# A change to a kernel

A Trainium2 kernel in Tile. Each change is traced through the code before it is run; then its result is given, and at the end why.

## The inputs

From the reference program:

~~~python
D_MODEL = 2048
BATCH = 1
SEQ = 256
DEPTH = 2
N_MIXERS = 3
ROPE_THETA = 500000.0
ROPE_FRACTION = 4
Q_BLOCK = 128
NORM_EPS = 1e-6
ADA_CHUNKS = 6
FFN_HIDDEN = -(-8 * D_MODEL // (3 * 256)) * 256
DA_HEADS = D_MODEL // 128
DA_QK_DIM = 64
DA_V_DIM = 2 * DA_QK_DIM
DA_Q_COLS = DA_HEADS * 2 * DA_QK_DIM
DA_IN = 2 * DA_Q_COLS + DA_HEADS * DA_V_DIM
SSD_INNER = 2 * D_MODEL
SSD_HEAD_DIM = 64
SSD_HEADS = SSD_INNER // SSD_HEAD_DIM
SSD_GROUPS = 8
SSD_HPG = SSD_HEADS // SSD_GROUPS
SSD_STATE = 128
SSD_CONV = 4
SSD_CHUNK = 128
SSD_CONV_DIM = SSD_INNER + 2 * SSD_GROUPS * SSD_STATE
SSD_IN = SSD_INNER + SSD_CONV_DIM + SSD_HEADS
SA_HEADS = D_MODEL // 128
SA_KV_HEADS = 4
SA_HEAD_DIM = 128
SA_REP = SA_HEADS // SA_KV_HEADS
IDX_HEADS = 16
IDX_DIM = 64
TOPK_MAX = 256
SA_IN = SA_HEADS * SA_HEAD_DIM + 2 * SA_KV_HEADS * SA_HEAD_DIM + IDX_HEADS * IDX_DIM + IDX_DIM + IDX_HEADS
kernel_name = 'hybrid_diffattn_ssd_dsa_block'
~~~

The reference program's inputs, by name, type and shape:

~~~text
x: float32 [1, 256, 2048]
c: float32 [1, 2048]
positions: int32 [1, 256]
norm1_g: float32 [2, 2048]
norm2_g: float32 [2, 2048]
ada_w: float32 [2, 2048, 12288]
ada_b: float32 [2, 12288]
ffn_w_gate_up: float32 [2, 2048, 11264]
ffn_w_down: float32 [2, 5632, 2048]
da_w_in: float32 [1, 2048, 6144]
da_w_out: float32 [1, 2048, 2048]
da_q_norm_g: float32 [1, 64]
da_k_norm_g: float32 [1, 64]
da_lambda_q1: float32 [1, 64]
da_lambda_k1: float32 [1, 64]
da_lambda_q2: float32 [1, 64]
da_lambda_k2: float32 [1, 64]
da_subln_g: float32 [1, 128]
ssd_w_in: float32 [1, 2048, 10304]
ssd_conv_w: float32 [1, 4, 6144]
ssd_conv_b: float32 [1, 6144]
ssd_dt_bias: float32 [1, 64]
ssd_a_log: float32 [1, 64]
ssd_d_skip: float32 [1, 64]
ssd_norm_g: float32 [1, 4096]
ssd_w_out: float32 [1, 4096, 2048]
sa_w_in: float32 [0, 2048, 4176]
sa_w_out: float32 [0, 2048, 2048]
sa_q_norm_g: float32 [0, 128]
sa_k_norm_g: float32 [0, 128]
sa_idx_k_norm_g: float32 [0, 64]
~~~

## The kernel

This version passes the check below. Parts that the changes do not touch are left out, as marked.

~~~python
import math
from collections import deque
from contextlib import ExitStack
import concourse.bass as bass
import concourse.tile as tile
from concourse import mybir
from concourse.bass_isa import ReduceOp
from concourse.masks import make_identity
from concourse._compat import with_exitstack
F32 = mybir.dt.float32
F32R = mybir.dt.float32r
BF16 = mybir.dt.bfloat16
I32 = mybir.dt.int32
AF = mybir.ActivationFunctionType
ALU = mybir.AluOpType
AX = mybir.AxisListType
PSUM = bass.MemoryType.PSUM
D = 2048
T = 256
F = 5632
EPS = 1e-6
NEG = -1.0e30
INV_FREQ = [1.0, 0.1939227432012558, 0.03760603070259094, 0.007292664609849453,
            0.0014142135623842478, 0.00027424818836152554, 5.3182957344688475e-05,
            1.0313385246263351e-05]
LAMBDA_INIT = 0.8 - 0.6 * math.exp(-0.3 * 0)
RAW_BUFS = 7
W_BUFS = 4
RIPE = 1
PACE = 2
N_EARLY = 6
EPI = 2
METER = 2000.0
def two_pi_parts():
    r = 2.0 * math.pi
    c1 = math.floor(r * 512.0) / 512.0
    r -= c1
    c2 = math.floor(r * 2.0 ** 21) / 2.0 ** 21
    r -= c2
    c3 = math.floor(r * 2.0 ** 33) / 2.0 ** 33
    return c1, c2, c3, r - c3
@with_exitstack
def block_kernel(ctx: ExitStack, tc: tile.TileContext, x, c, positions, norm1_g, norm2_g, ada_w, ada_b,
# ... lines 44 to 49 left out
        def __init__(self, engine, key, cost):
            self.engine, self.key, self.cost = engine, key, cost
        def __getattr__(self, name):
            fn = getattr(self.engine, name)
            def issue(dst, *a, **k):
                load[self.key] += self.cost(dst, a, k)
                return fn(dst, *a, **k)
            return issue
    def columns(ap):
        n = 1
        for d in ap.shape[1:]:
            n *= d
        return n
    pe = Metered(pe, "pe", lambda d, a, k: columns(d) * (0.42 if a and a[0].dtype == F32R else 0.84) + 3)
    dve = Metered(dve, "dve", lambda d, a, k: columns(d) * 1.04 + 65)
    const = ctx.enter_context(tc.tile_pool(name="const", bufs=1))
    rawp = ctx.enter_context(tc.tile_pool(name="rawp", bufs=RAW_BUFS))
    wp = ctx.enter_context(tc.tile_pool(name="wp", bufs=W_BUFS))
    actp = ctx.enter_context(tc.tile_pool(name="actp", bufs=8))
    rowp = ctx.enter_context(tc.tile_pool(name="rowp", bufs=1))
    t2 = ctx.enter_context(tc.tile_pool(name="t2", bufs=4))
    sm = ctx.enter_context(tc.tile_pool(name="sm", bufs=16))
    psum = ctx.enter_context(tc.tile_pool(name="psum", bufs=4, space=PSUM))
    ctx.enter_context(tc.manual_schedule())
    def bank(tag):
        return psum.tile([128, 512], F32, tag=tag, name=tag, bufs={"mm": 4, "wk": 3, "po": 1}[tag])
    def tmp(name="tmp"):
        return t2.tile([128, 512], F32, tag="t2", name=name)
    def small(n, name="sm"):
        return sm.tile([128, 8], F32, tag="sm", name=name)[:, :n]
    def bcast(ap1, n):
        return bass.AP(tensor=ap1.tensor, offset=ap1.offset, ap=[[0, 128], [1, n]])
# ... lines 82 to 87 left out
    ada = {"rate": 0.0, "acc": 0.0}
    free = {"wk": 3, "po": 1, "epi": EPI, "e0": 3, "e1": 1, "on": 1}
    def take(what, n=1):
        while free[what] < n:
            yield
        free[what] -= n
    def give(what, n=1):
        free[what] += n
# ... lines 96 to 98 left out
    def step_all():
        for g in list(active):
            if next(g, StopIteration) is StopIteration:
                active.remove(g)
        gap["n"] -= 1
        if pending and gap["n"] <= 0 and pending[0][0]():
            _, g, n = pending.popleft()
            gap["n"] = n
            if next(g, StopIteration) is not StopIteration:
                active.append(g)
    def room():
        if not ada.get("metered"):
            return True
        if max(load["dve"] + 1200.0 * len(ripe), load["dma"]) > load["pe"] + ada["metered"]:
            return False
        return True
    def tick():
        while ripe and ripe[0][0] <= 0:
            ripe.popleft()[1]()
        for r in ripe:
            r[0] -= 1
        ada["acc"] = min(ada["acc"] + ada["rate"], 4.0)
        for k in ("dve", "dma"):
            load[k] = max(load[k], load["pe"] - 4000.0)
        while ada["acc"] >= 1.0 and jobs and room():
            jobs.popleft()()
            ada["acc"] -= 1.0
# ... lines 126 to 128 left out
    def flush_jobs():
        while jobs or ripe:
            while ripe:
                ripe.popleft()[1]()
            if jobs:
                jobs.popleft()()
    def flush_steps():
        while active or pending:
            step_all()
    def step_until(gen):
        while gen in active:
            step_all()
    def pop():
        kind, fn = fifo.popleft()
        if kind == "c":
            fn()
            return
        if waiting["u"] <= 1:
            low_parts()
        done = fn()
        waiting[kind] -= 1 if done is None else done
        if kind == "u":
            tick()
    def flush():
        low_parts()
        while fifo:
            pop()
    def call(fn):
        fifo.append(("c", fn))
    def split_unit(w, row, col, n, p=wp):
        raw = rawp.tile([128, 2, 512], F32, tag="raw", name="raw")
        load["dma"] += 1460.0
        sp.dma_start(raw[:, :, :n], w[row:row + 256, col:col + n].rearrange("(a p) n -> p a n", p=128))
        wh = p.tile([128, 2, 512], F32R, tag="wh", name="wh", bufs=W_BUFS)
        wl = p.tile([128, 2, 512], F32R, tag="wl", name="wl", bufs=W_BUFS)
        act.copy(wh[:, :, :n], raw[:, :, :n])
        low_parts()
        lagging.append(lambda: dve.tensor_tensor(wl[:, :, :n], raw[:, :, :n], wh[:, :, :n].bitcast(F32),
                                                 op=ALU.subtract))
        return wh, wl
    def low_parts():
        while lagging:
            lagging.pop(0)()
    def push_unit(w, row, col, n, mm):
        while waiting["u"] >= limit["u"]:
            pop()
        u = split_unit(w, row, col, n)
        waiting["u"] += 1
        fifo.append(("u", lambda: mm(u)))
    def push_raw(w, row, col, fn):
        while waiting["a"] >= limit["a"]:
            pop()
        raw = rawp.tile([128, 2, 512], F32, tag="raw", name="raw")
        load["dma"] += 1460.0
        sp.dma_start(raw, w[row:row + 256, col:col + 512].rearrange("(a p) n -> p a n", p=128))
        waiting["a"] += 1
        fifo.append(("a", lambda: fn(raw)))
    def products(ps, hl, half, w, n, first, last):
        h, l = hl
        wh, wl = w
        for a in range(2):
            k = 2 * half + a
            pe.matmul(ps[:, :n], h[:, k, :], wh[:, a, :n], start=first and a == 0, stop=False)
            pe.matmul(ps[:, :n], h[:, k, :], wl[:, a, :n], start=False, stop=False)
            pe.matmul(ps[:, :n], l[:, k, :], wh[:, a, :n], start=False, stop=last and a == 1)
    class Banks:
        def __init__(self, tags=("mm", "mm")):
            self.tags = tags
            self.b = None
        def __call__(self):
            if self.b is None:
                self.b = [bank(t) for t in self.tags]
            return self.b
    tail = []
    def push_k4(bk, hq, w, row, col, n, first, last, keep=False):
        def run(u, half):
            def block(b):
                products(bk()[b], hq()[b], half, u, n, first and half == 0, last and half == 1)
            if keep:
                tail.append(block)
                return 0
            for b in range(2):
                block(b)
            return 1
        for half in range(2):
            push_unit(w, row + half * 256, col, n, lambda u, half=half: run(u, half))
    def split_act(src):
        h = actp.tile([128, 4, 128], F32R, tag="ah", name="ah")
        l = actp.tile([128, 4, 128], F32R, tag="al", name="al")
        act.copy(h, src)
        dve.tensor_tensor(l, src, h.bitcast(F32), op=ALU.subtract)
        return h, l
    ident = const.tile([128, 128], F32, name="ident")
    make_identity(nc, ident)
    class Columns:
        def __init__(self, groups):
            self.groups = groups
            self.st = rawp.tile([128, 8, 128], F32, tag="raw", name="stage")
            for i, (_, aps) in enumerate(groups):
                r = 0
                for a in aps:
                    pool.dma_start(self.st[r:r + a.shape[0], i, :], a)
                    r += a.shape[0]
        def finish(self, i):
            t = self.groups[i][0]
            n = t.shape[1]
            ps = bank("wk")
            pe.transpose(ps[:, :n], self.st[:n, i, :], ident[:n, :n])
            dve.tensor_copy(t, ps[:, :n])
    gcols = const.tile([128, 65], F32, name="gcols")
    bias_cols = [const.tile([128, 64], F32, name=f"bias{l}") for l in range(2)]
    bias_rows = ada_b.rearrange("l (v k p) -> l v k p", v=6, p=128)
    crows = rowp.tile([16, 128], F32, tag="acc", name="crows", bufs=2)
# ... lines 242 to 247 left out
    ps = bank("wk")
    pe.transpose(ps[:, :16], crows, ident[:16, :16])
    cT = const.tile([128, 16], F32, name="cT")
    act.activation(cT, ps[:, :16], AF.Silu)
    xt = [const.tile([128, D], F32, name=f"x_{b}") for b in range(2)]
    xq = [[xt[b][:, q * 512:(q + 1) * 512] for q in range(4)] for b in range(2)]
    ones = const.tile([128, 1], F32, name="ones")
    pool.memset(ones, 1.0)
    neghalf = const.tile([128, 16], F32, name="neghalf")
    pool.memset(neghalf, -0.5)
    c32 = const.tile([128, 1], F32, name="c32")
# ... lines 259 to 262 left out
    subc = const.tile([128, 1], F32, name="subc")
    def rstd_of(ss, n, count, name):
        v = small(n, name)
        pool.tensor_scalar(v, ss, 1.0 / count, EPS, op0=ALU.mult, op1=ALU.add)
        pool.tensor_tensor(v, v, neghalf[:, :n], op=ALU.pow)
        return v
    ssq = [[const.tile([128, 4], F32, name=f"ssq_{l}_{b}") for b in range(2)] for l in range(2)]
    def square_sum(src, dst):
        j = tmp("junk")
        act.activation(j, src, AF.Square, accum_out=dst)
    mods = {}
    def ada_job(layer, vec, finish, gate=False):
        st = {}
        last = 16 if gate else 15
        def unit(hf, k):
            def run():
                col = vec * D + hf * 1024
                raw = rawp.tile([128, 2, 512], F32, tag="raw", name="raw")
                rv = raw.rearrange("p a n -> p (a n)")
                load["dma"] += 1460.0
                if k == 16:
                    sp.dma_start(rv, bcast(ada_b[layer, col:col + 1024], 1024))
                else:
                    sp.dma_start(rv, ada_w[layer, k * 128:(k + 1) * 128, col:col + 1024])
                def use():
                    if k == 0:
                        st["acc"] = rowp.tile([128, 1024], F32, tag="acc", name="acc", bufs=2)
                        dve.tensor_scalar(st["acc"], rv, cT[:, 0:1], None, op0=ALU.mult)
                    else:
                        acc = st["acc"]
                        dve.scalar_tensor_tensor(acc, rv, 1.0 / 128.0 if k == 16 else cT[:, k:k + 1], acc,
                                                 op0=ALU.mult, op1=ALU.add)
                    if k == last:
                        acc = st["acc"]
                        ripe.append([1, lambda: finish(acc, hf)])
                ripe.append([RIPE, use])
            return run
        for hf in range(2):
            for k in range(last + 1):
                jobs.append(unit(hf, k))
    def to_cols(acc, finish):
        def steps():
            yield from take("wk")
            ps = bank("wk")
            for k in range(8):
                pe.matmul(ps[:, k:k + 1], acc[:, k * 128:(k + 1) * 128], ones, start=True, stop=True)
            yield
            finish(ps[:, :8])
            give("wk")
        active.append(steps())
    def fin_shift(key, bias):
        t = mods["T", key] = const.tile([128, 16], F32, name=f"sh{key}")
        def f(acc, hf):
            sl = slice(8 * hf, 8 * hf + 8)
            to_cols(acc, lambda ps: dve.tensor_tensor(t[:, sl], ps, bias[:, sl], op=ALU.add))
        return f
    def fin_scale(key, bias, g):
        t = mods["S", key] = const.tile([128, 16], F32, name=f"sc{key}")
        def f(acc, hf):
            sl = slice(8 * hf, 8 * hf + 8)
            def finish(ps):
                dve.tensor_tensor(t[:, sl], ps, bias[:, sl], op=ALU.add)
                dve.scalar_tensor_tensor(t[:, sl], t[:, sl], 1.0, g[:, sl], op0=ALU.add, op1=ALU.mult)
            to_cols(acc, finish)
        return f
    def fin_gate(key):
        def f(acc, hf):
            if hf == 0:
                mods["G", key] = rowp.tile([128, D], F32, tag="gate", name="gate")
            for i in range(2):
                o = hf * 1024 + i * 512
                pool.partition_all_reduce(mods["G", key][:, o:o + 512], acc[:, i * 512:(i + 1) * 512], 128,
                                          ReduceOp.add)
        return f
    class Norm:
        def __init__(self, par, S, Tm):
            self.par, self.S, self.Tm = par, S, Tm
            self.ps, self.r = {}, {}
            self.h = {q: [None, None] for q in range(4)}
        def rstd(self, b):
            s = small(1, "ssum")
            dve.tensor_reduce(s, ssq[self.par][b], axis=AX.X, op=ALU.add)
            self.r[b] = rstd_of(s, 1, D, "rstd")
        def start(self, b, q, tag="wk", on_dve=False):
            xn = tmp("xn")
            if on_dve:
                dve.tensor_scalar(xn, xq[b][q], self.r[b], None, op0=ALU.mult)
            else:
                act.mul(xn, xq[b][q], self.r[b])
            self.transposes(b, q, xn, tag)
        def transposes(self, b, q, xn, tag="wk"):
            ps = bank(tag)
            for i in range(4):
                pe.transpose(ps[:, i * 128:(i + 1) * 128], xn[:, i * 128:(i + 1) * 128], ident)
            self.ps[b, q] = ps
        def finish(self, b, q, on_act=False):
            ps = self.ps.pop((b, q))
            hm = tmp("hm")
            hm3 = hm.rearrange("p (k t) -> p k t", k=4)
            if on_act:
                h = actp.tile([128, 4, 128], F32R, tag="ah", name="ah")
                l = actp.tile([128, 4, 128], F32R, tag="al", name="al")
                for i in range(4):
                    k = 4 * q + i
                    act.activation(h[:, i, :], ps[:, i * 128:(i + 1) * 128], AF.Identity,
                                   bias=self.Tm[:, k:k + 1], scale=self.S[:, k:k + 1])
            for i in range(4):
                k = 4 * q + i
                dve.tensor_scalar(hm[:, i * 128:(i + 1) * 128], ps[:, i * 128:(i + 1) * 128],
                                  self.S[:, k:k + 1], self.Tm[:, k:k + 1], op0=ALU.mult, op1=ALU.add)
            if on_act:
                dve.tensor_tensor(l, hm3, h.bitcast(F32), op=ALU.subtract)
                self.h[q][b] = (h, l)
            else:
                self.h[q][b] = split_act(hm3)
        def push(self, w, col, n, bk, after=None):
            for q in range(4):
                push_k4(bk, lambda q=q: self.h[q], w, q * 512, col, n, q == 0, q == 3)
                if after and q == 1:
                    call(after)
    def cross(resid, norm, w, col, n, bk, xp, leave):
        xs = [split_unit(w, u * 256, col, n, xp) for u in range(4)]
        def first(b, q):
            for i in range(2):
                products(bk()[b], norm.h[q][b], i, xs[2 * q + i], n, q == 0 and i == 0, False)
        flush()
        for t in tail:
            t(0)
        resid(0)
        norm.rstd(0)
        for t in tail:
            t(1)
        waiting["u"] -= len(tail)
        tail.clear()
        norm.start(0, 0, on_dve=True)
        norm.start(0, 1)
        norm.finish(0, 0, True)
        first(0, 0)
        resid(1)
        norm.rstd(1)
        norm.finish(0, 1)
        norm.start(1, 0, on_dve=True)
        first(0, 1)
        norm.start(1, 1, "po")
        norm.finish(1, 0, True)
        norm.finish(1, 1)
        norm.start(0, 2)
        first(1, 0)
        first(1, 1)
        norm.start(1, 2)
        leave()
        for q in (2, 3):
            for b in range(2):
                norm.finish(b, q)
            if q == 2:
                norm.start(0, 3)
                norm.start(1, 3, "po")
            push_k4(bk, lambda q=q: norm.h[q], w, q * 512, col, n, False, q == 3)
    def residual(ps, b, ch, gate, par, final=False):
        t = tmp("res")
        dve.tensor_tensor(t, ps, gate[:, ch * 512:(ch + 1) * 512], op=ALU.mult)
        dve.tensor_tensor(xq[b][ch], xq[b][ch], t, op=ALU.add)
        if final:
            sp.dma_start(out[0, b * 128:(b + 1) * 128, ch * 512:(ch + 1) * 512], xq[b][ch])
        else:
            square_sum(xq[b][ch], ssq[par][b][:, ch:ch + 1])
    def residuals(bk, ch, key, par, final=False, blocks=(0, 1)):
        for b in blocks:
            residual(bk()[b], b, ch, mods["G", key], par, final)
    ph = ExitStack()
    dc = ph.enter_context(tc.tile_pool(name="dc", bufs=1))
    op_ = ph.enter_context(tc.tile_pool(name="op", bufs=8))
    pha = ExitStack()
    dp = pha.enter_context(tc.tile_pool(name="dp", bufs=1))
    cT32 = dp.tile([128, 512], F32, tag="on", name="cT32", bufs=1).rearrange("p (k m) -> p k m", m=32)
    dve.tensor_copy(cT32, cT[:, :, None].to_broadcast([128, 16, 32]))
    posi = dc.tile([128, 2], I32, name="posi")
    pool.dma_start(posi, positions.rearrange("o (b t) -> t (o b)", t=128))
    gbs, gcol = {}, {}
    for nm, g in (("q", q_g), ("k", k_g)):
        gbs[nm] = dc.tile([128, 16], F32, name=f"gb{nm}")
        pool.dma_start(gbs[nm], bcast(g[0], 16))
        gcol[nm] = dc.tile([128, 1], F32, name=f"gc{nm}")
        for cc in range(2):
            pool.dma_start(gcol[nm][64 * cc:64 * cc + 64, :], g[0].rearrange("(d o) -> d o", o=1))
    lv = cols0.st[:, 4:6, :].rearrange("p a (i d) -> p (a i) d", d=64)
    for i, v in enumerate((lq1, lk1, lq2, lk2)):
        pool.dma_start(lv[:, i, :], bcast(v[0], 64))
    ls = dc.tile([128, 2], F32, name="ls")
    def rotary_tables():
        posf = dc.tile([128, 2], F32, name="posf")
        dve.tensor_copy(posf, posi)
        ang = dc.tile([128, 2, 8], F32, name="ang")
        for i in range(8):
            dve.tensor_scalar(ang[:, :, i], posf, INV_FREQ[i], None, op0=ALU.mult)
        lm = tmp("lm")[:, :128].rearrange("p (i d) -> p i d", i=2)
        dve.tensor_tensor(lm, lv[:, 0:4:2, :], lv[:, 1:4:2, :], op=ALU.mult)
        dve.tensor_reduce(ls, lm, axis=AX.X, op=ALU.add)
# ... lines 461 to 463 left out
        for name, off in (("sin", 0.0), ("cos", 0.25)):
            t = dc.tile([128, 2, 8], F32, name=name)
            kk = dc.tile([128, 2, 8], F32, name=name + "k")
            kh = dc.tile([128, 2, 8], F32, name=name + "h")
# ... lines 468 to 471 left out
            dve.tensor_scalar(kh, kh, -1.5 * 2.0 ** 35, None, op0=ALU.add)
            dve.tensor_tensor(kk, kk, kh, op=ALU.subtract)
            yield
            src = ang
# ... lines 476 to 490 left out
        yield
        dve.tensor_tensor(nlam, ls[:, 1:2], ls[:, 0:1], op=ALU.subtract)
        dve.tensor_scalar(nlam, nlam, -LAMBDA_INIT, None, op0=ALU.add)
        for nm, sc in (("q", 0.125), ("k", 1.0)):
            gb, gc = gbs[nm], gcol[nm]
            A = dc.tile([128, 2, 16], F32, name=f"A{nm}")
            Bt = dc.tile([128, 2, 16], F32, name=f"B{nm}")
# ... lines 498 to 511 left out
    nlam = dc.tile([128, 1], F32, name="nlam")
    negm = dc.tile([128, 128], BF16, name="negm")
# ... lines 514 to 516 left out
    identb = dc.tile([128, 128], BF16, name="identb")
    dve.tensor_copy(identb, ident)
    S0 = const.tile([128, 16], F32, name="S0")
    T0 = const.tile([128, 16], F32, name="T0")
    norm_a = Norm(0, S0, T0)
    hT = norm_a.h
    def push_mods(q, item):
        sl = slice(4 * q, 4 * q + 4)
        for vec in range(2):
            st = {}
            def use(raw, u, st=st, vec=vec):
                if u == 0:
                    st["ps"] = bank(("po", "wk")[vec])
                for a in range(2):
                    k = 2 * u + a
                    g = k % 4
                    pe.matmul(st["ps"][32 * g:32 * g + 32, :], cT32[:, k, :], raw[:, a, :], start=(k < 4),
                              stop=(k >= 12), tile_position=(0, 32 * g), skip_group_check=True)
                if u == 7:
                    st["sb"] = tmp("adasb")
                    act.copy(st["sb"], st["ps"])
            def finish(st=st, vec=vec):
                ps2 = bank("wk")
                for i in range(4):
                    pe.matmul(ps2[:, i:i + 1], st["sb"][:, i * 128:(i + 1) * 128], c32, start=True, stop=True)
                t = S0 if vec else T0
                dve.tensor_tensor(t[:, sl], ps2[:, :4], b_cols[0, vec][:, sl], op=ALU.add)
                if vec:
                    dve.scalar_tensor_tensor(t[:, sl], t[:, sl], 1.0, n1c[0][:, sl], op0=ALU.add, op1=ALU.mult)
            for u in range(8):
                item(8 * vec + u)
                push_raw(ada_w[0], u * 256, vec * D + q * 512, lambda raw, u=u, use=use: use(raw, u))
                if u == 2 and vec == 1:
                    call(shift_finish)
                if u == 5 and vec == 1:
                    call(lambda: [norm_a.transposes(b, q, xns[b, q]) for b in range(2)])
            if vec == 0:
                shift_finish = finish
        return finish
    oT = [[] for _ in range(4)]
    wi = da_in[0]
# ... lines 558 to 561 left out
    def epilogue(nm, dst, n, src):
# ... lines 563 to 582 left out
        for b in range(2):
            rt = dp.tile([128, 8, 16], F32, tag="rt", name="rt", bufs=2)
# ... lines 585 to 595 left out
        for b in range(2):
# ... lines 597 to 601 left out
            act.activation(dst[:, :, b * 128:(b + 1) * 128], ps.rearrange("p (h t) -> p h t", h=4),
                           AF.Copy, scale=gcol[nm])
            give("wk")
        give("epi")
        ready[n] = dst
    def complete(n, src, in_psum):
        hg, i = keys[n]
        nm = ("q", "k", "v")[i]
        def ahead():
            return hg >= 2 and (begun, ended)[i == 2][hg - 2] < 3
        if in_psum:
            while ahead():
                step_all()
            if i < 2:
                tiles = []
                for b in range(2):
                    t = dp.tile([128, 512], F32, tag="qn", name="qn", bufs=2)
                    act.copy(t, src[b])
                    tiles.append(t)
                src = tiles
        def steps(src=src):
            while ahead():
                yield
            if i == 2:
                v = dp.tile([128, 2, 512], F32, tag="v", name="v", bufs=2)
                for b in range(2):
                    act.copy(v[:, b, :], src[b])
                ready[n] = v
            else:
                dst = dp.tile([128, 4, 256], F32, tag=f"{nm}T", name=f"{nm}T", bufs=2)
                yield from epilogue(nm, dst, n, src)
# ... lines 633 to 638 left out
    def attend(hg, qb, heads):
# ... lines 640 to 645 left out
        for i, h in enumerate(heads):
            for cc in range(2):
                r = slice(64 * cc, 64 * cc + 64)
                o = s3[cc][:, i, :]
                pe.matmul(o, qT[r, h, qb * 128:(qb + 1) * 128], kT[r, h, :nk], start=True, stop=False)
                pe.matmul(o[:, nk - 128:], identb, negm, start=False, stop=True)
        yield from take("e0")
        yield from take("e1")
# ... lines 654 to 658 left out
        for cc in range(2):
            m, n = mx[:, 4 * cc:4 * cc + nh], sums[:, 4 * cc:4 * cc + nh]
            dve.tensor_reduce(m, s3[cc], axis=AX.X, op=ALU.max, negate=True)
            ex = dp.tile([128, 512], F32, tag=f"e{cc}", name=f"e{cc}", bufs=(3, 1)[cc])
            ex = ex.rearrange("p (h k) -> p h k", h=nh)
            for i in range(nh):
                act.activation(ex[:, i, :], s3[cc][:, i, :], AF.Exp, bias=m[:, i:i + 1], accum_out=n[:, i:i + 1])
            e.append(ex)
        give("wk", 2)
# ... lines 668 to 680 left out
        ps = bank("wk")
# ... lines 682 to 686 left out
        a = e[0]
        act.copy(a, p3)
        give("wk")
        yield
# ... lines 691 to 693 left out
        if heads[0] == 0:
            yield from take("po")
            pos[hg, qb] = bank("po")
        while (hg, qb) not in pos:
            yield
        po = pos[hg, qb]
        for i, h in enumerate(heads):
            for kb in range(qb + 1):
                pe.matmul(po[:, h * 128:(h + 1) * 128], a[:, i, kb * 128:(kb + 1) * 128],
                          v[:, kb, h * 128:(h + 1) * 128], start=(kb == 0), stop=(kb == qb))
        give("e0")
# ... lines 705 to 711 left out
        for h in range(4):
            hs = slice(h * 128, (h + 1) * 128)
            act.activation(sq[:, hs], po[:, hs], AF.Square, accum_out=ss[:, h:h + 1])
        on = dp.tile([128, 512], F32, tag="on", name="on", bufs=1)
        act.copy(on, po)
        give("po")
        yield
        pool.tensor_tensor(ss, ss, r0, op=ALU.mult)
# ... lines 720 to 728 left out
        ps = bank("wk")
# ... lines 730 to 734 left out
        oh = op_.tile([128, 4, 128], F32R, tag="oh", name="oh")
        ol = op_.tile([128, 4, 128], F32R, tag="ol", name="ol")
        act.activation(oh, ps3, AF.Copy, scale=subc)
        dve.scalar_tensor_tensor(ol, ps3, subc, oh.bitcast(F32), op0=ALU.mult, op1=ALU.subtract)
        give("wk")
        oT[hg].append((oh, ol))
    for hg in range(4):
        for qb, heads in ((0, (0, 1, 2, 3)), (1, (0, 1)), (1, (2, 3))):
            pending.append((lambda hg=hg: index[hg, 0] in ready and index[hg, 1] in ready,
                            attend(hg, qb, heads), PACE))
    def push_early(n, q, half):
# ... lines 746 to 749 left out
        def run(u):
            for b in range(2):
                products(bk()[b], hT[q][b], half, u, 512, half == 0, half == 1)
        push_unit(wi, q * 512 + half * 256, i * D + hg * 512, 512, run)
        if half == 1:
            def collect():
                if q == 0:
                    tg = ("oh", "ol")[n % 2]
                    part[n] = [op_.tile([128, 4, 128], F32, tag=tg, name=f"part{tg}")
                               .rearrange("p a n -> p (a n)") for b in range(2)]
                for b in range(2):
                    if q == 0:
                        act.copy(part[n][b], bk()[b])
                    else:
                        dve.tensor_tensor(part[n][b], part[n][b], bk()[b], op=ALU.add)
                if q == 3:
                    complete(n, part[n], False)
            call(collect)
    ada_job(0, 3, fin_shift("f0", b_cols[0, 3]))
    ada_job(0, 4, fin_scale("f0", b_cols[0, 4], n2c[0]))
    ada_job(0, 2, fin_gate("m0"), gate=True)
    xns = {}
    e0s = [dp.tile([128, 512], F32, tag="e0", name="e0", bufs=3) for b in range(2)]
    e1s = [dp.tile([128, 512], F32, tag=t, name=t, bufs=n) for t, n in (("e0", 3), ("e1", 1))]
    vs = dp.tile([128, 2, 512], F32, tag="v", name="v", bufs=2)
    vs = [vs[:, b, :] for b in range(2)]
    def first_item(i):
# ... lines 777 to 779 left out
        elif i == 7:
            def small_columns():
                for k in range(3):
                    cols0.finish(k)
                dve.tensor_scalar(subc, gcols[:, 64:65], 1.0 - LAMBDA_INIT, None, op0=ALU.mult)
            call(small_columns)
        elif i in (6, 9):
            b = i // 9
            def squares():
                for q in range(4):
                    square_sum(xq[b][q], ssq[0][b][:, q:q + 1])
                norm_a.rstd(b)
            call(squares)
        elif i == 11:
            def normed():
                for q in range(4):
                    for b in range(2):
                        t = xns[b, q] = (tmp("xn") if q == 0 else (e0s, e1s, vs)[q - 1][b])
                        act.mul(t, xq[b][q], norm_a.r[b])
            call(normed)
    LAG = 7
# ... lines 801 to 803 left out
    def item(i, q):
        if q == 0:
            first_item(i)
            return
        if i == (1 if q == 1 else 2):
            call(scale_finish[q - 1])
        if i == (2 if q == 1 else 4):
            call(lambda: [norm_a.finish(b, q - 1) for b in range(2)])
        p = 16 * (q - 1) + i
        if p == 3:
            flush()
        if p == 4 or i == LAG and q > 1:
            todo.extend((n, q - 1, half) for n in range(n_early) for half in range(2))
            span[:] = p, 16 * q + LAG - 1
        while todo and len(todo) * (span[1] - span[0]) > 2 * n_early * (span[1] - p):
            push_early(*todo.popleft())
    for q in range(4):
        if q == 1:
            call(lambda: active.append(rotary_tables()))
            call(lambda: ada.update(rate=2.0, metered=METER))
        scale_finish[q] = push_mods(q, lambda i, q=q: item(i, q))
    call(scale_finish[3])
    call(lambda: [norm_a.finish(b, 3) for b in range(2)])
    while todo:
        push_early(*todo.popleft())
    call(lambda: ada.update(rate=2.0))
    for n in range(n_early):
        for half in range(2):
            push_early(n, 3, half)
    for n in range(n_early, 12):
        hg, i = keys[n]
        bk = Banks()
        norm_a.push(wi, i * D + hg * 512, 512, bk)
        call(lambda n=n, bk=bk: complete(n, bk(), True))
    wo = da_out[0]
    bks = [Banks(t) for t in (("mm", "mm"), ("mm", "mm"), ("wk", "wk"), ("wk", "po"))]
    for ch in (0, 1):
        for g in range(3):
            push_k4(bks[ch], lambda g=g: oT[g], wo, g * 512, ch * 512, 512, g == 0, False)
    call(flush_steps)
    for ch in (0, 1):
        push_k4(bks[ch], lambda: oT[3], wo, 3 * 512, ch * 512, 512, False, True)
    for ch in (2, 3):
        for g in range(4):
            push_k4(bks[ch], lambda g=g: oT[g], wo, g * 512, ch * 512, 512, g == 0, g == 3, ch == 3 and g >= 2)
            if (ch, g) == (2, 2):
                call(flush_jobs)
            if g == 3 and ch == 2 or ch == 3 and g < 2:
                call(lambda i=(0, 1, 2)[(g + 1) % 4]: residuals(bks[i], i, "m0", 1))
    pha.close()
    phx = ExitStack()
    xp = phx.enter_context(tc.tile_pool(name="xp0", bufs=1))
    def leave_da():
        phx.close()
        ph.close()
    def dump(end):
        flush()
        for b in range(2):
            for t in tail:
                t(b)
            end["resid"](b)
        end["leave"]()
        for b in range(2):
            sp.dma_start(out[0, b * 128:(b + 1) * 128, :], xt[b])
    end = {"resid": lambda b: residuals(bks[3], 3, "m0", 1, blocks=(b,)), "xp": xp, "leave": leave_da}
    if upto == "da":
        dump(end)
        return
    def ffn(layer, end, first_jobs, final):
        key = f"f{layer}"
        st = {}
        top, low = ExitStack(), ExitStack()
        wgu, wdn = ffn_gu[layer], ffn_dn[layer]
        norm = Norm(1, mods["S", key], mods["T", key])
        def enter():
            end["leave"]()
            if layer == 0:
                ssd_consts()
            st["low"] = low.enter_context(tc.tile_pool(name=f"low{layer}", bufs=1))
            st["top"] = top.enter_context(tc.tile_pool(name=f"top{layer}", bufs=1))
            first_jobs()
            ada.update(rate=len(jobs) / 164, metered=0)
        aT = []
        def gate_done(bk, sg):
            for b in range(2):
                s = tmp("sg")
                act.activation(s, bk()[b], AF.Silu)
                sg.append(s)
        def up_done(j, bk, sg):
            for b in range(2):
                dve.tensor_tensor(sg[b], sg[b], bk()[b], op=ALU.mult)
            def rest():
                yield
                at = []
                for b in range(2):
                    ps = bank("wk")
                    for i in range(4):
                        pe.transpose(ps[:, i * 128:(i + 1) * 128], sg[b][:, i * 128:(i + 1) * 128], ident)
                    t = st["top" if j < 6 else "low"].tile([128, 4, 128], F32, name=f"aT_{j}_{b}")
                    act.copy(t, ps.rearrange("p (k t) -> p k t", k=4))
                    at.append(t)
                aT.append(at)
            active.append(rest())
        hl = {}
        def split(j):
            hl[j] = [split_act(aT[j][b]) for b in range(2)]
        for j in range(11):
            sg = []
            bk = Banks()
            if j == 0:
                cross(end["resid"], norm, wgu, 0, 512, bk, end["xp"], enter)
            else:
                norm.push(wgu, j * 512, 512, bk)
            call(lambda bk=bk, sg=sg: gate_done(bk, sg))
            bk = Banks()
            norm.push(wgu, F + j * 512, 512, bk, (lambda: split(0)) if j == 10 else None)
            call(lambda j=j, bk=bk, sg=sg: up_done(j, bk, sg))
            if layer == 0 and j in (2, 4):
                call(ssd_load if j == 2 else ssd_finish)
        nxt = {}
        def down():
            flush_jobs()
            ada_job(layer, 5, fin_gate(key), gate=True)
            ada["rate"] = 34 / 72
        def free_top():
            top.close()
            if not final:
                phx = ExitStack()
                nxt["xp"] = phx.enter_context(tc.tile_pool(name=f"xp{layer + 1}", bufs=1))
                nxt["leave"] = lambda: (phx.close(), low.close())
        call(down)
        bks = [Banks(t) for t in (("mm", "mm"), ("mm", "mm"), ("wk", "wk"), ("wk", "po"))]
        order = [(j, ch) for j in range(9) for ch in range(4)]
        order += [(j, ch) for j in (9, 10) for ch in range(3)] + [(9, 3), (10, 3)]
        for j, ch in order:
            if (j, ch) == (0, 2):
                call(flush_steps)
            push_k4(bks[ch], lambda j=j: hl[j], wdn, j * 512, ch * 512, 512, j == 0, j == 10, j >= 9 and ch == 3)
            if ch == 0 and j < 10:
                call(lambda j=j: split(j + 1))
            if (j, ch) == (6, 0):
                call(free_top)
            if j == 10 and ch < 3:
                if ch == 0:
                    call(flush_jobs)
                call(lambda ch=ch: residuals(bks[ch], ch, key, 0, final))
        nxt["resid"] = lambda b: residuals(bks[3], 3, key, 0, final, blocks=(b,))
        if final:
            flush()
# ... lines 953 to 958 left out
    H = {}
    def ssd_consts():
        const2 = ctx.enter_context(tc.tile_pool(name="const2", bufs=1))
        for nm, n in (("cw0", 96), ("cw1", 96), ("cb", 80), ("dsk", 64), ("aneg", 64), ("dtb", 64)):
            H[nm] = const2.tile([128, n], F32, name=nm)
    def ssd_load():
        cwv = conv_w[0].rearrange("w (k p) -> (w k) p", p=128)
        H["cols"] = Columns([(H["cw0"], [cwv[0:96]]), (H["cw1"], [cwv[96:192]]),
                             (H["cb"], [conv_b[0].rearrange("(k p) -> k p", p=128),
                                        ssd_ng[0].rearrange("(k p) -> k p", p=128)])])
        for nm, v in (("dsk", d_skip), ("aneg", a_log), ("dtb", dt_bias)):
            act.dma_start(H[nm], bcast(v[0], 64))
    def ssd_finish():
        for i in range(3):
            H["cols"].finish(i)
        act.activation(H["aneg"], H["aneg"], AF.Exp)
        dve.tensor_scalar(H["aneg"], H["aneg"], -1.0, None, op0=ALU.mult)
    def jobs0():
        ada_job(1, 0, fin_shift("m1", b_cols[1, 0]))
        ada_job(1, 1, fin_scale("m1", b_cols[1, 1], n1c[1]))
        ada_job(1, 3, fin_shift("f1", b_cols[1, 3]))
    end = ffn(0, end, jobs0, False)
    if upto == "ffn0":
        dump(end)
        return
    ph, phd, phb = ExitStack(), ExitStack(), ExitStack()
    S = {}
    norm = Norm(0, mods["S", "m1"], mods["T", "m1"])
    acd = tc.dram_tile([64, 256], F32, name="acd")
    ada_f1 = fin_scale("f1", b_cols[1, 4], n2c[1])
    def enter():
        end["leave"]()
        sc_ = ph.enter_context(tc.tile_pool(name="sc", bufs=1))
        for g in range(8):
            S["yT", g] = sc_.tile([128, 2, 4, 128], F32, name=f"yT{g}")
        sd = phd.enter_context(tc.tile_pool(name="sd", bufs=1))
        S["cb"] = sd.tile([128, 8, 384], F32, name="cb")
        for nm in ("dt", "acum"):
            S[nm] = sd.tile([128, 2, 64], F32, name=nm)
        for nm in ("toend", "eac1"):
            S[nm] = sd.tile([128, 64], F32, name=nm)
        bp = S["bp"] = phb.enter_context(tc.tile_pool(name="bp", bufs=1))
        S["all1"] = bp.tile([128, 128], F32, name="all1")
        pool.memset(S["all1"], 1.0)
        tri = S["tri"] = bp.tile([128, 128], F32, name="tri")
# ... lines 1004 to 1006 left out
        S["bc"] = bp.tile([128, 16, 256], F32, name="bc")
        ada_job(1, 4, ada_f1)
        ada_job(1, 2, fin_gate("m1"), gate=True)
        ada["rate"] = len(jobs) / 180
    def tap(j, ct):
        t = H[f"cw{j // 2}"]
        i = (j % 2) * 48 + ct
        return t[:, i:i + 1]
    def conv(ps, dst, ct):
        act.activation(dst, ps, AF.Identity, bias=H["cb"][:, ct:ct + 1], scale=tap(3, ct))
        for j in range(3):
            s = 3 - j
            dve.scalar_tensor_tensor(dst[:, s:], ps[:, :256 - s], tap(j, ct), dst[:, s:],
                                     op0=ALU.mult, op1=ALU.add)
    def conv_tiles(banks, n, dst, cts):
        for b in range(2):
            act.copy(dst[:, :, b * 128:(b + 1) * 128], banks[b][:, :n * 128].rearrange("p (k c) -> p k c", k=n))
        yield
        for p in range(0, n, 2):
# ... lines 1026 to 1036 left out
    def start(gen):
        if next(gen, StopIteration) is not StopIteration:
            active.append(gen)
        return gen
    def step_sizes(ps):
        bp, dt, acum = S["bp"], S["dt"], S["acum"]
        xr, e, z, z2, s = [bp.tile([128, 2, 64], F32, name=f"dt_{i}") for i in range(5)]
# ... lines 1044 to 1063 left out
        ps = bank("wk")
        for b in range(2):
            pe.matmul(ps[:, b * 64:(b + 1) * 64], S["tri"], z[:, b, :], start=True, stop=True)
        pe.matmul(ps[:, 128:192], S["all1"], z[:, 0, :], start=True, stop=True)
        dve.tensor_copy(acum, ps[:, 0:128].rearrange("p (b h) -> p b h", b=2))
        dve.tensor_tensor(S["toend"], ps[:, 128:192], acum[:, 0, :], op=ALU.subtract)
        yield
        act.activation(S["toend"], S["toend"], AF.Exp)
        act.activation(S["eac1"], acum[:, 1, :], AF.Exp)
        ps = bank("wk")
        for b in range(2):
            pe.transpose(ps[0:64, b * 128:(b + 1) * 128], acum[:, b, :], ident)
        at = bp.tile([64, 256], F32, name="at")
# ... lines 1077 to 1079 left out
    def state_products():
        bc, cb, tri = S["bc"], S["cb"], S["tri"]
        for g in range(8):
            ps = bank("wk")
            pe.matmul(ps[:, 0:256], bc[:, g, 0:128], bc[:, 8 + g, :], start=True, stop=True)
            pe.matmul(ps[:, 256:384], bc[:, g, 128:256], bc[:, 8 + g, 128:256], start=True, stop=True)
            dve.tensor_tensor(cb[:, g, 0:128], ps[:, 0:128], tri, op=ALU.mult)
            act.copy(cb[:, g, 128:256], ps[:, 128:256])
            dve.tensor_tensor(cb[:, g, 256:384], ps[:, 256:384], tri, op=ALU.mult)
            if g % 2:
                yield
    def hb(ap):
        return ap[:, :, None].to_broadcast([128, 8, 64])
    def h3(ap):
        return ap.rearrange("p (h d) -> p h d", d=64)
    def x_steps(g, banks):
        gp, h0 = S["gp"], 8 * g
        xc = gp.tile([128, 4, 256], F32, tag="xc", name="xc")
        yield from conv_tiles(banks, 4, xc, 4 * g)
        while g and yg[g - 1] in active:
            yield
        xdt = S["xdt", g] = gp.tile([128, 2, 512], F32, tag="xdt", name="xdt")
        xsd = S["xsd", g] = gp.tile([128, 2, 512], F32, tag="xsd", name="xsd")
# ... lines 1103 to 1109 left out
    def load_decay(g):
        abc = S["abc", g] = S["gp"].tile([128, 8, 256], F32, tag="abc", name="abc")
        sp.dma_start(abc, bass.AP(tensor=acd.tensor, offset=acd.offset + 8 * g * 256,
                                  ap=[[0, 128], [256, 8], [1, 256]]))
    def y_steps(g, sz):
# ... lines 1115 to 1117 left out
        for b in range(2):
            for h in range(8):
                act.activation(dec[b][:, h, :], dec[b][:, h, :], AF.Relu, bias=acum[:, b, h0 + h:h0 + h + 1],
                               scale=-1.0)
            yield
        act.activation(dec[0], dec[0], AF.Exp, scale=-1.0)
        yield
        xdt, xsd = S["xdt", g], S["xsd", g]
        act.activation(dec[1], dec[1], AF.Exp, scale=-1.0)
        def masked(b):
            cbd = cb[:, g, 0:128] if b == 0 else cb[:, g, 256:384]
            dve.tensor_tensor(dec[b], dec[b], cbd[:, None, :].to_broadcast([128, 8, 128]), op=ALU.mult)
        def intra(b):
            py = bank("wk")
            for h in range(8):
                pe.matmul(py[:, h * 64:(h + 1) * 64], dec[b][:, h, :], xdt[:, b, h * 64:(h + 1) * 64],
                          start=True, stop=True)
            return py
        masked(0)
# ... lines 1137 to 1140 left out
        py = intra(0)
# ... lines 1142 to 1144 left out
        pi = bank("wk")
        pe.matmul(pi, cb[:, g, 128:256], xe, start=True, stop=True)
        dve.tensor_tensor(y[0], py, y[0], op=ALU.add)
        dve.tensor_tensor(y[0], y[0], sz[:, 0, :], op=ALU.mult)
        S["free", g] = True
        yield
        ss = [small(1, "yss") for _ in range(2)]
# ... lines 1152 to 1189 left out
                def then():
                    yield from last
                    yield from state_products()
# ... lines 1193 to 1196 left out
    for g in range(8):
        bk = Banks()
        norm.push(wi, 4096 + g * 512, 512, bk)
        def take_x(g=g, bk=bk):
            if g == 0:
                flush_steps()
                phb.close()
                S["gp"] = phb.enter_context(tc.tile_pool(name="gp", bufs=1))
            else:
                step_until(xg[g - 1])
                while ("free", g - 1) not in S:
                    step_all()
            load_decay(g)
            xg[g] = start(x_steps(g, bk()))
# ... lines 1211 to 1213 left out
        def take_z(g=g, bk=bk):
            step_until(xg[g])
            if g:
                step_until(yg[g - 1])
            sz = S["gp"].tile([128, 2, 512], F32, tag="sz", name="sz")
            for b in range(2):
                act.activation(sz[:, b, :], bk()[b], AF.Silu)
            yg[g] = start(y_steps(g, sz))
# ... lines 1222 to 1224 left out
    def split(cp, g):
        if g == 7 and cp == 0:
            flush_steps()
        hl[cp, g] = [split_act(S["yT", g][:, b]) for b in range(2)]
    nxt = {}
    def free_work():
        phb.close()
        phd.close()
        phx = ExitStack()
        nxt["xp"] = phx.enter_context(tc.tile_pool(name="xp_s", bufs=1))
        nxt["leave"] = lambda: (phx.close(), ph.close())
    order = [(g, ch) for g in range(8) for ch in (0, 1)] + [(g, ch) for g in range(6) for ch in (2, 3)]
    order += [(6, 2), (7, 2), (6, 3), (7, 3)]
    bks = [Banks(t) for t in (("mm", "mm"), ("mm", "mm"), ("wk", "wk"), ("wk", "po"))]
    seen = []
    for g, ch in order:
# ... lines 1241 to 1246 left out
    for g, ch in order:
# ... lines 1248 to 1253 left out
        push_k4(bks[ch], lambda cp=cp, g=g: hl[cp, g], wo, g * 512, ch * 512, 512, g == 0, g == 7, g >= 6 and ch == 3)
# ... lines 1255 to 1264 left out
_INS = ['x', 'c', 'positions', 'norm1_g', 'norm2_g', 'ada_w', 'ada_b', 'ffn_w_gate_up', 'ffn_w_down',
# ... lines 1266 to 1268 left out
def kernel(**inputs):
# ... lines 1270 to 1274 left out
    for name in _INS:
        a = _np.ascontiguousarray(inputs[name])
        arrays[f"in_{name}"] = a
        args.append(nc.dram_tensor(f"in_{name}", a.shape, mybir.dt.from_np(a.dtype), kind="ExternalInput").ap())
    o = nc.dram_tensor("out_0", (1, T, D), F32, kind="ExternalOutput").ap()
# ... lines 1280 to 1284 left out
~~~

## The check

Each version is built for the chip and then run in the instruction-level simulator with its race detector on. The run must end, and the outputs must be finite and agree with the reference within bounds. A version can fail by a data race, a semaphore race, a deadlock, NaN or inf, wrong values, a read of memory that it has not written, or a refusal by the build. The simulator fills memory that was never written with NaN and refuses most reads of bytes that still belong to an earlier tile. Tile gives a tile its slot at its first write; tiles of one tag take their slots in the order in which the code first writes them, while other ready work may be reordered; a deadlock over slots is found when the kernel is built.

## Change 1, to the kernel above

~~~diff
--- before.py
+++ after.py
@@ -343,13 +343,13 @@
             s = small(1, "ssum")
             dve.tensor_reduce(s, ssq[self.par][b], axis=AX.X, op=ALU.add)
             self.r[b] = rstd_of(s, 1, D, "rstd")
-        def start(self, b, q, tag="wk", on_dve=False):
+        def scaled(self, b, q, on_dve=False):
             xn = tmp("xn")
             if on_dve:
                 dve.tensor_scalar(xn, xq[b][q], self.r[b], None, op0=ALU.mult)
             else:
                 act.mul(xn, xq[b][q], self.r[b])
-            self.transposes(b, q, xn, tag)
+            return xn
         def transposes(self, b, q, xn, tag="wk"):
             ps = bank(tag)
             for i in range(4):
@@ -358,23 +358,25 @@
         def finish(self, b, q, on_act=False):
             ps = self.ps.pop((b, q))
             hm = tmp("hm")
+            h = actp.tile([128, 4, 128], F32R, tag="ah", name="ah")
+            l = actp.tile([128, 4, 128], F32R, tag="al", name="al")
             hm3 = hm.rearrange("p (k t) -> p k t", k=4)
-            if on_act:
-                h = actp.tile([128, 4, 128], F32R, tag="ah", name="ah")
-                l = actp.tile([128, 4, 128], F32R, tag="al", name="al")
-                for i in range(4):
+            for a in range(2):
+                for i in (2 * a, 2 * a + 1):
                     k = 4 * q + i
-                    act.activation(h[:, i, :], ps[:, i * 128:(i + 1) * 128], AF.Identity,
-                                   bias=self.Tm[:, k:k + 1], scale=self.S[:, k:k + 1])
-            for i in range(4):
-                k = 4 * q + i
-                dve.tensor_scalar(hm[:, i * 128:(i + 1) * 128], ps[:, i * 128:(i + 1) * 128],
-                                  self.S[:, k:k + 1], self.Tm[:, k:k + 1], op0=ALU.mult, op1=ALU.add)
-            if on_act:
-                dve.tensor_tensor(l, hm3, h.bitcast(F32), op=ALU.subtract)
-                self.h[q][b] = (h, l)
-            else:
-                self.h[q][b] = split_act(hm3)
+                    o, p = hm3[:, i, :], ps[:, i * 128:(i + 1) * 128]
+                    if on_act:
+                        act.activation(o, p, AF.Identity, bias=self.Tm[:, k:k + 1], scale=self.S[:, k:k + 1])
+                    else:
+                        dve.tensor_scalar(o, p, self.S[:, k:k + 1], self.Tm[:, k:k + 1],
+                                          op0=ALU.mult, op1=ALU.add)
+            for a in range(2):
+                k2 = slice(2 * a, 2 * a + 2)
+                act.copy(h[:, k2, :], hm3[:, k2, :])
+            for a in range(2):
+                k2 = slice(2 * a, 2 * a + 2)
+                dve.tensor_tensor(l[:, k2, :], hm3[:, k2, :], h[:, k2, :].bitcast(F32), op=ALU.subtract)
+            self.h[q][b] = (h, l)
         def push(self, w, col, n, bk, after=None):
             for q in range(4):
                 push_k4(bk, lambda q=q: self.h[q], w, q * 512, col, n, q == 0, q == 3)
@@ -394,30 +396,35 @@
             t(1)
         waiting["u"] -= len(tail)
         tail.clear()
-        norm.start(0, 0, on_dve=True)
-        norm.start(0, 1)
-        norm.finish(0, 0, True)
-        first(0, 0)
+        norm.transposes(0, 0, norm.scaled(0, 0, True))
+        norm.transposes(0, 1, norm.scaled(0, 1))
+        norm.finish(0, 0)
+        xn02 = norm.scaled(0, 2)
         resid(1)
         norm.rstd(1)
-        norm.finish(0, 1)
-        norm.start(1, 0, on_dve=True)
+        first(0, 0)
+        norm.finish(0, 1, True)
+        norm.transposes(1, 0, norm.scaled(1, 0, True))
         first(0, 1)
-        norm.start(1, 1, "po")
-        norm.finish(1, 0, True)
-        norm.finish(1, 1)
-        norm.start(0, 2)
+        norm.transposes(1, 1, norm.scaled(1, 1), "po")
+        norm.finish(1, 0)
+        norm.transposes(0, 2, xn02)
+        xn12 = norm.scaled(1, 2)
+        norm.finish(1, 1, True)
         first(1, 0)
+        norm.finish(0, 2)
+        norm.transposes(1, 2, xn12)
         first(1, 1)
-        norm.start(1, 2)
         leave()
+        norm.transposes(0, 3, norm.scaled(0, 3))
+        norm.transposes(1, 3, norm.scaled(1, 3), "po")
+        norm.finish(1, 2, True)
         for q in (2, 3):
-            for b in range(2):
-                norm.finish(b, q)
-            if q == 2:
-                norm.start(0, 3)
-                norm.start(1, 3, "po")
+            if q == 3:
+                norm.finish(0, 3)
+                norm.finish(1, 3, True)
             push_k4(bk, lambda q=q: norm.h[q], w, q * 512, col, n, False, q == 3)
+            low_parts()
     def residual(ps, b, ch, gate, par, final=False):
         t = tmp("res")
         dve.tensor_tensor(t, ps, gate[:, ch * 512:(ch + 1) * 512], op=ALU.mult)
@@ -846,10 +853,10 @@
     for ch in (2, 3):
         for g in range(4):
             push_k4(bks[ch], lambda g=g: oT[g], wo, g * 512, ch * 512, 512, g == 0, g == 3, ch == 3 and g >= 2)
-            if (ch, g) == (2, 2):
+            if (ch, g) == (2, 1):
                 call(flush_jobs)
-            if g == 3 and ch == 2 or ch == 3 and g < 2:
-                call(lambda i=(0, 1, 2)[(g + 1) % 4]: residuals(bks[i], i, "m0", 1))
+            if (ch, g) in ((2, 2), (2, 3), (3, 0)):
+                call(lambda i={2: 0, 3: 1, 0: 2}[g]: residuals(bks[i], i, "m0", 1))
     pha.close()
     phx = ExitStack()
     xp = phx.enter_context(tc.tile_pool(name="xp0", bufs=1))
~~~

### Trace

1. Hunks in diff order.
 - `start` becomes `scaled`, which returns `xn` (tag `t2`, 4 slots); callers now issue `transposes` themselves.
 - `finish` writes all of `hm` on ACT or on DVE, then `act.copy` into `h` by halves, then DVE subtracts into `l`. Tags `ah`, `al`, `t2`.
 - `cross` gets a new order over tags `wk` (3 banks), `po` (1) and `t2`, plus `low_parts()` after each push.
 - In attention's output projection, `flush_jobs` moves from (2,2) to (2,1), and the residuals for 0, 1, 2 move to (2,2), (2,3), (3,0).

2. Values in `finish`. `hm3` is `[128,4,128]` and `o = hm3[:, i, :]` is `[128,128]`, matching the slice of `ps`. The loop over a=0,1 with i in (0,1),(2,3) covers all four blocks. ACT's Identity gives scale*in+bias with `[128,1]` pointers, the same expression as the DVE form. `h` is the rounded copy of `hm3` and `l = hm3 - h`, as `split_act` computes. Halves `0:2` and `2:4` cover both tiles, and `self.h[q][b] = (h, l)` is set on both paths. Formerly `on_act` had ACT and DVE both read the bank; now a single engine reads it, so bank sharing shrinks.

3. Does any printed caller still use `norm.start`? The calls in `cross` are all replaced, and `push_mods` calls `norm_a.transposes` directly, whose signature is unchanged. The module's `start(gen)` is a different function. Some lines of `first_item`, and of the SSD part where the second kind of `cross` call would sit, are left out; nothing printed there names the method.

4. PSUM banks in `cross`. On entry, residuals 2 have been emitted, so `bks[3]` holds one `wk` and the `po`. `resid(0)` reads the `wk` bank before any new one. In code order: T00 takes wk, T01 takes wk, finish(0,0) releases one (1 live), finish(0,1) releases (0), T10 takes (1). T11 takes `po`: its last holder is `bks[3][1]`, read by `dve.tensor_tensor(t, ps, gate...)` in `resid(1)`, emitted before. finish(1,0) leaves 0, T02 makes 1, finish(1,1,True) frees `po`, finish(0,2) leaves 0, T12 makes 1, T03 makes 2, T13 takes `po`, finish(1,2) leaves one `wk` plus `po`. At most two `wk` are live.

5. That one `wk` and the `po` stay live across the q=2 push. The old code also ran `start(0,3)` and `start(1,3,"po")` before this push and finished them at q=3, so the held set is identical. A generator's `wk` then has two free banks, and a third request can be served when the DVE reads an earlier generator's bank, which does not depend on the later PE write. How often generators are stepped sits in left-out lines of `tick`.

6. Could the early `xn02` starve `t2`? First writes after `resid(0)`: xn00, xn01, hm00, xn02, res, junk. When `res` is written, xn00 and xn01 have had their transposes emitted, and hm00 its subtraction; only xn02 is pinned. Then hm01, xn10, xn11, hm10 follow, each with its last reader emitted before the next few, still with xn02 pinned. T02 releases it before xn12 is written. xn12 is pinned over hm11 and hm02, then T12 frees it. Pinned plus passing tiles never need five at once, since each slot wanted is released by an instruction already emitted. Emission order is therefore free of a cycle.

7. Engine queues. PE: T00, T01, first(0,0), T10, first(0,1), T11, T02, first(1,0), T12, first(1,1), T03, T13. first(0,0) needs h00 and l00, whose ACT copies and DVE subtractions precede `resid(1)`. T10 needs xn10, which is behind finish(0,1)'s subtractions on DVE; those need ACT copies and T01 only. first(1,0) needs finish(1,0), emitted before T02. No instruction waits on a later one.

8. Data for `scaled(0,2)` before `resid(1)`. It reads `xq[0][2]`, updated by residuals 2 before the cross, and `self.r[0]` from `norm.rstd(0)`, after `resid(0)`. `resid(1)` writes block 1 only. `scaled(1,*)` comes after `norm.rstd(1)`. The `sm` tag has 16 slots; a handful are written between the rstd and its last use in `scaled(·,3)`.

9. `leave()` closes `xp`. The matmul readers are the four `first` calls; first(1,1) is the last and precedes `leave()`. The fourth unit's lagging `wl` write is run by `flush()`, which begins with `low_parts()`. Tiles xn and hm are in `t2`, h and l in `actp`, neither closed. T03 and the rest come after `leave()` and touch no closed pool.

10. h availability at push. q=2 uses h[2][0] from finish(0,2) and h[2][1] from finish(1,2,True), both before the loop. q=3 uses both finishes inside `if q == 3`, ahead of `push_k4`. Popped lambdas read `norm.h[q]` after that. The 8 `ah` and 8 `al` slots hold 4 x 2 tiles; all earlier users were emitted before the first `finish`.

11. The extra `low_parts()` writes the last `wl` sooner. Its `wh` was already written under the same 4-slot rotation, with `waiting["u"] >= limit["u"]` pops ahead, so `wl` needs no release that `wh` did not need. The list is emptied, so nothing is emitted twice.

12. Output projection. Chunks 0 and 1 receive their last products from `oT[3]` before ch=2 starts, so residuals 0 at (2,2) and 1 at (2,3) read complete banks. Chunk 2 is complete at (2,3) and its residual is at (3,0). The map `{2: 0, 3: 1, 0: 2}` matches the three keys. `mods["G","m0"]` is filled by `fin_gate`, forced by `flush_jobs` at (2,1), before residual 0. Are shift or scale jobs still queued then, making `to_cols` pile up on the two `acc` slots? They stand ahead of the 34 gate jobs in a list of 98, with well over a hundred units popped since the rate was set; moving the flush by 4 units matters only if `room()` held them back almost entirely. `mods["S"/"T","f0"]` gain more steps before `cross`, not fewer.

13. Weighing: no fault was found. The riskiest access is T11 into `po` together with the long-lived xn02; the `po` case is closed by `resid(1)` reading the bank earlier in the code, and xn02 by `norm.transposes(0, 2, xn02)` ahead of `xn12`. Residual doubt lies in the job backlog at the earlier flush. The forecast is a pass.

Verdict before the run: it passes the check (chance of passing: 87 in 100).

### Result

The version passed the check.

## Why change 1 passed

A near version read memory that it had not written, or went out of bounds:

~~~text
RuntimeError: Attempt to read data for sbuf tensor ssq_1_0_114 (id: 21) accessed memory that's partially uninitialized
~~~

From that version to this one:

~~~diff
--- before.py
+++ after.py
@@ -857,5 +857,5 @@
                 call(flush_jobs)
             if (ch, g) in ((2, 2), (2, 3), (3, 0)):
-                call(lambda i=(0, 1, 2)[g - 2]: residuals(bks[i], i, "m0", 1))
+                call(lambda i={2: 0, 3: 1, 0: 2}[g]: residuals(bks[i], i, "m0", 1))
     pha.close()
     phx = ExitStack()
~~~

Three residual calls move one group earlier in attention's output projection, so the chunk number must be recomputed from `g`. The printed `{2: 0, 3: 1, 0: 2}[g]` gives chunk 0 at (2,2), 1 at (2,3) and 2 at (3,0). Each chunk's products are complete by then, and `call(flush_jobs)` at (2,1) comes before the first read of the gate. Chunk 3 follows through `end["resid"]`.

The near version wrote `(0, 1, 2)[g - 2]`. At `g == 0` the index is -2, which Python takes as the middle element, 1. Chunk 1 was thus handled twice and chunk 2 never. `residual` is what writes `ssq[par][b][:, ch:ch + 1]`, so column 2 of the four stayed unwritten, and `norm.rstd(0)` reduces the whole of `ssq[self.par][b]` with `par` 1. That is the partly uninitialized `ssq_1_0` of the message; the reading instruction is not printed, but this reduction is the likely one. The column count comes from the code, the refusal from the message.

In `cross`, `resid(1)` reads the `po` bank before `norm.transposes(1, 1, norm.scaled(1, 1), "po")` takes it, and `norm.transposes(0, 2, xn02)` releases the early tile before `xn12` is written. A simulator pass settles nothing about the chip.

The trace in hindsight. The forecast was right. Step 12 decided it: it took the map key by key and placed each chunk's last product before its residual, which is where the near version broke. It did not say that an unvisited chunk leaves a column of `ssq` unwritten. One statement there is false: "moving the flush by 4 units". The move from (2,2) to (2,1) passes one `push_k4`, whose `for half in range(2)` makes 2 units. Its 98 jobs recount as 32 + 32 + 34. Step 5 rested on left-out generator lines, step 12 on how far `room()` holds jobs back; the pass shows that neither stopped this build and run.

To carry over. When calls keyed by a wrapping loop index are shifted, evaluate the new index expression at every key, the wrapped one included, since a negative Python index silently repeats one chunk and skips another. Then check that each column of the statistic reduced later still has a writer.
